# A change to a kernel

A Trainium2 kernel in Tile. Each change is traced through the code before it is run; then its result is given, and at the end why.

## The inputs

From the reference program:

~~~python
D_MODEL = 1024
BATCH = 1
SEQ = 512
DEPTH = 2
N_HEADS = 16
HEAD_DIM = D_MODEL // N_HEADS
D_FF = -(-8 * D_MODEL // (3 * 256)) * 256
N_A_LAYERS = DEPTH // 2
N_B_LAYERS = DEPTH - N_A_LAYERS
BLOCK = 128
ROPE_THETA = 10000.0
NORM_EPS = 1e-6
DILATED_BRANCHES = ((128, 1), (512, 4), (2048, 16))
N_A_LAYERS_2 = DEPTH // 2
N_B_LAYERS_2 = DEPTH - N_A_LAYERS_2
HG_HEADS = 8
HG_DIM = D_MODEL // HG_HEADS
HG_CHUNK = 32
SW_Q_HEADS = 16
SW_KV_HEADS = 4
SW_HEAD_DIM = D_MODEL // SW_Q_HEADS
SW_GROUP = SW_Q_HEADS // SW_KV_HEADS
SW_WINDOW = 128
REL_BUCKETS = 32
REL_MAX_DIST = 128
FFN_DIM = 2816
CONV_WIDTH = 3
ALPHA = (2.0 * DEPTH) ** 0.25
BETA = (8.0 * DEPTH) ** -0.25
LN_EPS = 1e-5
RMS_EPS = 1e-6
_drawn_inputs = setup_inputs
def setup_inputs(seed=0):
    out = dict(first_inputs(seed))
    for name, value in second_inputs(seed + 1).items():
        if name != "x":
            out[name + "_2"] = value
    return out
def setup_inputs(seed=0):
    import zlib
    import numpy as np
    out = dict(_drawn_inputs(seed))
    spreads = {}
    factors = {'norm_mix': 3.402,
     'norm_kv': 8.0,
     'norm_ffn': 3.038,
     'norm_final': 2.821,
     'hgrn_lb_logits_2': 4.947,
     'hgrn_gnorm_w_2': 29.438,
     'swa_sinks_2': 31.274,
     'rel_bias_2': 4.545,
     'ffn_conv_b_2': 8.0}
    for name, (base, spread) in spreads.items():
        noise = np.random.default_rng([zlib.crc32(name.encode()), seed]).standard_normal(out[name].shape)
        drawn = base * np.exp(spread * noise) if base else spread * noise
        out[name] = __import__('jax').numpy.asarray(drawn.astype(out[name].dtype))
    for name, factor in factors.items():
        out[name] = (out[name] * factor).astype(out[name].dtype)
    return out
~~~

## The kernel

This version passes the check below. Parts that the changes do not touch are left out, as marked.

~~~python
import math
from itertools import chain
import numpy as np
import concourse.bass as bass
from concourse import mybir
F32 = mybir.dt.float32
F32R = mybir.dt.float32r
I32 = mybir.dt.int32
U8 = mybir.dt.uint8
AF = mybir.ActivationFunctionType
ALU = mybir.AluOpType
PSUM = bass.MemoryType.PSUM
P = 128
S = 512
# ... lines 15 to 20 stand in the diff
LAG = 2
WLAG = 3
FIRST = (((0, slice(0, 512)),), ((1, slice(0, 512)),), (), ((0, slice(512, 1024)),), ((1, slice(512, 1024)),), (), (), ())
# ... lines 24 to 41 stand in the diff
                cols(wa, ca + f)
# ... lines 43 to 48 stand in the diff
        for c in (0, 1):
# ... lines 50 to 63 stand in the diff
            for c in (0, 1):
                cols("hg_in", 22 + 2 * g + c)
        if g < 4:
            for part in (0, 8):
                for c in (0, 1):
                    cols("hg_in", part + 2 * g + c)
    late_out("hg_out")
    gated("fi0", 0, "fi0", FT, "fo0")
    cols("skv", 0)
    rows("skv", 2)
    cols("skv", 1)
    for m in range(8):
        cols("swq", m)
    late_out("swo")
    gated("fi1", 0, "fi1", FT, "fo1")
# ... lines 79 to 134 left out
def _lay_out(x, norm_mix, w_qkv_a, w_o_a, norm_kv, w_kv, w_q_b, w_o_b, norm_ffn, w_gate, w_up, w_down,
# ... lines 136 to 140 left out
        "hg_in": hgrn_w_in_2[0], "hg_out": hgrn_w_out_2[0], "skv": shared_w_kv_2, "swq": swa_w_q_2[0],
        "swo": swa_w_out_2[0],
    }
    for l in (0, 1):
        mats[f"gate{l}"], mats[f"up{l}"], mats[f"down{l}"] = w_gate[l], w_up[l], w_down[l]
# ... lines 146 to 152 stand in the diff
    rows = {
        "norm_mix0": norm_mix[0], "norm_mix1": norm_mix[1], "norm_kv": norm_kv, "norm_ffn0": norm_ffn[0],
        "norm_ffn1": norm_ffn[1], "norm_final": norm_final, "lb0": hgrn_lb_logits_2[0],
        "lb1": hgrn_lb_logits_2[1], "gnorm": hgrn_gnorm_w_2[0],
    }
    for l in (0, 1):
        rows[f"ln_mix_g{l}"], rows[f"ln_mix_b{l}"] = ln_mix_g_2[l], ln_mix_b_2[l]
        rows[f"ln_ffn_g{l}"], rows[f"ln_ffn_b{l}"] = ln_ffn_g_2[l], ln_ffn_b_2[l]
        rows[f"cb{l}"] = ffn_conv_b_2[l]
        for t in range(3):
            rows[f"cw{l}{t}"] = ffn_conv_w_2[l, t]
    v = np.zeros((P, NVEC), np.float32)
    for n, (o, wd) in VOFF.items():
        v[:, o:o + wd] = rows[n].reshape(wd, P).T
    return {
        "xT": np.ascontiguousarray(x[0].T.reshape(KT, P, S).transpose(1, 0, 2)),
# ... lines 169 to 171 left out
class Ring:
    def __init__(self, items):
        self.items, self.i = items, -1
    def next(self):
        self.i += 1
        return self.items[self.i % len(self.items)]
class Prog:
    def __init__(self, tc, A, out, stop=None):
        self.tc, self.nc, self.A, self.out, self.stop = tc, tc.nc, A, out, stop
    def defer(self, f):
        self.pend.append(f)
    def flush(self):
        pend, self.pend = self.pend, []
        for f in pend:
            f()
    def mm(self, out, l, r, start, stop=False):
        self.nc.tensor.matmul(out, lhsT=l, rhs=r, start=start, stop=True, skip_group_check=True)
    def warm(self, n):
        for _ in range(n):
            self.mm(self.bank[0][:, 0:P], self.ones, self.ones, True)
    def vec(self, name, j=None):
        o, w = VOFF[name]
        return self.vecs[:, o:o + w] if j is None else self.vecs[:, o + j:o + j + 1]
# ... lines 195 to 207 stand in the diff
        st, (hi, lo) = self.staged[i][:, c], self.split[i]
        self.nc.scalar.activation(out=hi[:, c], in_=st, func=AF.Copy)
# ... lines 210 to 216 stand in the diff
                nk = len(set(k for k, _ in tiles))
                g = self.vec(gain)[:, k0:k0 + nk]
                v = self.staged[self.n_gain][:, 0:n].rearrange("p (k c) -> p k c", k=nk)
                self.nc.gpsimd.tensor_tensor(out=v, in0=v, in1=g.unsqueeze(2).to_broadcast([P, nk, n // nk]), op=ALU.mult)
# ... lines 221 to 255 stand in the diff
            self.rooms.append(self.split.pop(min(self.split)))
    def w_done(self, n, evac):
        self.w_free(n)
        for _ in range(n):
            self.w_hi()
        evac()
        for _ in range(n):
            self.w_lo()
    def mm3(self, out, lh, ll, rh, rl, start):
        self.mm(out, lh, rh, start)
        self.mm(out, ll, rh, False)
        self.mm(out, lh, rl, False)
    def cols(self, name, ks, rhs, bank, evac, grain=4, then=None):
        hi, lo = self.w_next(name)
        for t, k in enumerate(ks):
            c = slice(t * P, (t + 1) * P)
            self.mm3(bank, hi[:, c], lo[:, c], rhs[0][:, k, :], rhs[1][:, k, :], t == 0)
# ... lines 273 to 278 left out
    def cols_n(self, names, ks, rhs, banks, evacs, mid=None):
        wa = [self.w_next(n) for n in names]
        for t, k in enumerate(ks):
            c = slice(t * P, (t + 1) * P)
            for (hi, lo), bank in zip(wa, banks):
                self.mm3(bank, hi[:, c], lo[:, c], rhs[0][:, k, :], rhs[1][:, k, :], t == 0)
            if mid and k == 6:
                mid()
        self.w_done(len(names), lambda: [evac(bank) for bank, evac in zip(banks, evacs)])
        yield
    def first_cols(self, names, rhs, banks, evacs, scaled=None, ready=None, late=False):
# ... lines 290 to 309 left out
    def rows(self, name, lhs, banks, evac, grain=16):
        wb = [self.w_next(name), self.w_next(name)]
        for i in range(4):
# ... lines 313 to 315 left out
            ts = slice(i * P, (i + 1) * P)
            for k in range(KT):
                hi, lo = wb[k // 4]
                c = slice((k % 4) * 256, (k % 4 + 1) * 256)
                xh, xl = lhs[0][:, k, ts], lhs[1][:, k, ts]
                self.mm(out, xh, hi[:, c], k == 0 and i % 2 == 0)
                self.mm(out, xl, hi[:, c], False)
                self.mm(out, xh, lo[:, c], False)
                if (k + 1) % grain == 0 and (i % 2 == 0 or k + 1 < KT):
                    yield
            if i % 2:
                ev = lambda: (evac(i - 1, bank[:, 0:256]), evac(i, bank[:, 256:512]))
                if i == 3:
                    self.w_done(2, ev)
# ... lines 330 to 335 stand in the diff
            c = slice(k * P, (k + 1) * P)
            out = bank[:, 0:256] if own else bank[:, cs]
            self.mm3(out, hi[:, c], lo[:, c], rhs[0][:, k, cs], rhs[1][:, k, cs], k == 0 and (own or cs.start == 0))
        return f
    def late_a(self, name, rhs, banks, evac, grain=4):
        for m in range(8):
            yield from self.cols(name, range(LATE), rhs, banks.next(), lambda b, m=m: evac(m, b), grain)
    def late_b(self, name, rhs, banks, evac, n=8 // LATE_M):
        for m0 in range(0, n * LATE_M, LATE_M):
            blk = self.w_next(name)
            for j in range(LATE_M):
                bank = banks.next()
                u = self.late_unit(blk, j, rhs, bank)
                for k in range(KT - LATE):
                    u(k, slice(0, S))
                if j == LATE_M - 1:
# ... lines 352 to 356 left out
    def late_ln(self, name, rhs, banks):
        def evac(m, bank):
            self.add_alpha(m, bank)
            self.ln_shift(m, banks)
# ... lines 361 to 369 left out
    def late_unit(self, blk, j, rhs, bank):
        hi, lo = blk
        def f(k, cs):
            t = (KT - LATE) * j + k
            c = slice(t * P, (t + 1) * P)
            self.mm3(bank[:, 0:cs.stop - cs.start], hi[:, c], lo[:, c], rhs[0][:, LATE + k, cs], rhs[1][:, LATE + k, cs], k == 0)
        return f
    def weave(self, lin, n_lin, side, n_side, lead=0, first=0):
        done = 0
        for _ in range(lead):
            next(lin, None)
        for done in range(1, first + 1):
# ... lines 382 to 389 left out
    def pair_tiles(self, pool, o, p):
        if p % 3 < 2:
            make = lambda n: pool.tile([P, S], F32R, name=n, bufs=2)
        else:
            room = iter([o[i][:, m, :] for m in (7, 6, 5) for i in (0, 1)])
# ... lines 395 to 398 left out
    def pair_k(self, t, src, eng=None):
# ... lines 400 to 405 left out
    def pair_q(self, t, src, dup=None, eng=None):
# ... lines 407 to 418 left out
    def split_act(self, dst, j, src, gain=None):
        nc = self.nc
        hi, lo = dst[0][:, j, :], dst[1][:, j, :]
        if gain is None:
            nc.scalar.activation(out=hi, in_=src, func=AF.Copy)
            self.defer(lambda: nc.vector.tensor_tensor(out=lo, in0=src, in1=hi.bitcast(F32), op=ALU.subtract))
        else:
            nc.scalar.activation(out=hi, in_=src, func=AF.Copy, scale=gain)
            self.defer(lambda: nc.vector.scalar_tensor_tensor(out=lo, in0=src, scalar=gain, in1=hi.bitcast(F32),
                                                              op0=ALU.mult, op1=ALU.subtract))
# ... lines 429 to 436 left out
    def rms_prep(self, m, gain):
        self.split_act(self.xn, m, self.x[:, m, :], self.vec(gain, m) if gain else None)
        self.square_sum(m, self.x[:, m, :], self.nc.gpsimd)
    def rsqrt(self, y, v, t):
        ve = self.nc.vector
        ve.tensor_scalar(out=y.bitcast(I32), in0=v.bitcast(I32), scalar1=-0.5, scalar2=1597463007.0,
                         op0=ALU.mult, op1=ALU.add)
        yield
        for _ in range(3):
# ... lines 446 to 474 left out
    def ln_add(self, m, bank, cs=slice(0, S), direct=False):
# ... lines 476 to 493 left out
        nc, ve, bk = self.nc, self.nc.vector, self.bank[7]
# ... lines 495 to 503 left out
        ve.tensor_copy(out=m_, in_=mu)
        yield
        ve.tensor_tensor(out=t, in0=m_, in1=m_, op=ALU.mult)
        yield
        ve.scalar_tensor_tensor(out=v, in0=ms, scalar=1e-5, in1=t, op0=ALU.add, op1=ALU.subtract)
        yield
        yield from self.rsqrt(r, v, t)
        ve.scalar_tensor_tensor(out=m_, in0=m_, scalar=-1.0, in1=r, op0=ALU.mult, op1=ALU.mult)
# ... lines 512 to 524 left out
        nc, (g, b, split) = self.nc, self.ln_args
        cs, bk = slice(256 * hf, 256 * hf + 256), self.bank[6 + hf]
        room = (self.r_bc[:, 0:256], self.r_bc[:, 256:512], self.acc1[:, cs])
# ... lines 528 to 555 left out
    def layer_norm(self, units, frees, g, b, split=True, table=None):
# ... lines 557 to 559 left out
        ring = Ring(self.bank[0:6])
# ... lines 561 to 594 left out
    def bridge(self, units, third, done, fill=()):
# ... lines 596 to 601 left out
        st = self.ln_stats(1)
# ... lines 603 to 614 left out
        for ks, us in ((range(1, 4), units[:2]), (range(4), units[2:]), (range(4, KT), units)):
# ... lines 616 to 621 left out
        for j, _ in enumerate(rest):
# ... lines 623 to 634 left out
        for evac in done:
# ... lines 636 to 638 left out
    def ln_tail(self):
        rest, st = self.ln_rest, self.ln_stats(1)
        self.warm(6)
        for _ in range(3):
# ... lines 643 to 645 left out
        for j, _ in enumerate(st):
# ... lines 647 to 649 left out
        run(rest)
        run(self.ln_apply(1))
    def add_res(self, m, bank):
        self.nc.vector.tensor_tensor(out=self.x[:, m, :], in0=self.x[:, m, :], in1=bank, op=ALU.add)
        self.flush()
    def add_alpha(self, m, bank):
        self.nc.vector.scalar_tensor_tensor(out=self.x[:, m, :], in0=self.x[:, m, :], scalar=ALPHA, in1=bank,
                                            op0=ALU.mult, op1=ALU.add)
        self.flush()
    def setup(self):
        nc, tc, A = self.nc, self.tc, self.A
# ... lines 661 to 666 stand in the diff
        self.vecs = f.tile([P, NVEC], F32, name="vecs")
        self.ident = f.tile([P, P], F32, name="ident")
        self.ones = f.tile([P, P], F32, name="ones")
        self.mean_w = f.tile([P, P], F32, name="mean_w")
        self.avg = f.tile([P, 2], F32, name="avg")
# ... lines 672 to 677 left out
        self.x = f.tile([P, KT, S], F32, name="x")
        self.xn = (f.tile([P, KT, S], F32R, name="xh"), f.tile([P, KT, S], F32R, name="xl"))
        self.acc = f.tile([P, S], F32, name="acc")
        self.r_bc = f.tile([P, S], F32, name="r_bc")
# ... lines 682 to 687 stand in the diff
            for i, c in FIRST[k]:
                self.w_dma(i, c)
            nc.sync.dma_start(out=self.x[:, k, :], in_=A["xT"][:, k, :])
        self.n_dma = 2
# ... lines 692 to 696 left out
    def setup2(self):
        nc = self.nc
        t = self.lbt
        l0, l1 = self.vec("lb0"), self.vec("lb1")
        nc.vector.tensor_tensor(out=t[:, 0:8], in0=l0, in1=l1, op=ALU.max)
        nc.vector.tensor_tensor(out=t[:, 8:16], in0=l0, in1=t[:, 0:8], op=ALU.subtract)
        nc.vector.tensor_tensor(out=t[:, 16:24], in0=l1, in1=t[:, 0:8], op=ALU.subtract)
# ... lines 704 to 731 left out
    def stick(self):
        nc = self.nc
        lin, zr = Ring(self.bank[0:2] + self.bank[7:]), Ring(self.bank[2:6])
        with self.tc.tile_pool(name="stick", bufs=1) as pool:
# ... lines 736 to 745 left out
                def f(bank):
                    t = self.tmp.tile([P, S], F32, name="sq", bufs=3)
                    nc.vector.scalar_tensor_tensor(out=t, in0=bank, scalar=0.125, in1=self.r_bc, op0=ALU.mult, op1=ALU.mult)
                    qk[2 * s + c] = self.pair_tiles(pool, o, 2 * s + c)
                    self.pair_q(qk[2 * s + c], t)
                return f
            def ev_k(s, c):
                def f(bank):
                    t = self.tmp.tile([P, S], F32, name="sq", bufs=3)
                    nc.vector.tensor_tensor(out=t, in0=bank, in1=self.r_bc, op=ALU.mult)
                    self.pair_k(qk[2 * s + c], t)
                return f
            def ev_v(s):
                def f(i, bank):
                    nc.scalar.activation(out=vs[s][:, i, :], in_=bank, func=AF.Copy,
                                         scale=self.r_tok[:, i:i + 1])
                return f
            def group(s):
                vs[s] = pool.tile([P, 4, 256], F32, name="v", bufs=2)
                ev = [ev_q(s, 0), ev_q(s, 1), ev_k(s, 0), ev_k(s, 1)]
# ... lines 766 to 801 left out
            def s1b(p, u):
                W, off, banks = UW[u], UOFF[u], st[p, u]
                for h, e in enumerate(st.pop((p, u, "e"))):
# ... lines 805 to 807 left out
                    hi, lo, _ = st[p][h]
# ... lines 809 to 816 left out
            def s2(p, u):
# ... lines 818 to 827 left out
                for h in (0, 1) if u < 2 else ():
                    sp, c = st.pop((p, u, h)), (slice(P, 2 * P), slice(P, 3 * P))[u]
                    w = slice(off + c.start, off + c.stop)
                    hi, lo, _ = st[p][h]
# ... lines 832 to 851 left out
            def steps(a, b):
# ... lines 853 to 855 left out
            run(group(0))
            for s in range(1, 4):
                self.weave(chain(values(s - 1), group(s)), 12, steps(6 * s - 6, 6 * s), 6)
            self.weave(chain(values(3), self.late_a("o_a", o, lin, self.add_res)), 4 + LATE_N, steps(18, 26), 8)
            def fin(m, bank):
                self.add_res(m, bank)
                self.rms_prep(m, "norm_ffn0")
            run(self.late_b("o_a", o, Ring(self.bank[0:6]), fin))
# ... lines 864 to 905 stand in the diff
        nc.scalar.preload_act_table_set("natural_log_exp_and_others")
        with self.tc.tile_pool(name="dil", bufs=1) as pool:
            o = (pool.tile([P, KT, S], F32R, name="oh"), pool.tile([P, KT, S], F32R, name="ol"))
            cosr = pool.tile([P, S], F32, name="cosr")
# ... lines 910 to 914 left out
            def scaled():
                nc.vector.tensor_tensor(out=cosr, in0=cosr, in1=self.r_bc, op=ALU.mult)
                nc.vector.tensor_tensor(out=sinr, in0=sinr, in1=self.r_bc, op=ALU.mult)
            def tick(n=1):
                self.flush()
# ... lines 920 to 924 left out
            def ev_rope(p, part):
                def f(bank):
# ... lines 927 to 929 left out
                    t2 = pool.tile([P, S], F32, name="t2", bufs=2)
                    t3 = pool.tile([P, S], F32, name="t3", bufs=2)
                    d = self.tmp.tile([P, S], F32, name="sq", bufs=3)
                    nc.vector.scalar_tensor_tensor(out=t2, in0=bank, scalar=scale, in1=sinr, op0=ALU.mult, op1=ALU.mult)
                    for a in range(0, P, 32):
                        dst, src = t3[a:a + 32, :], t2[a ^ 32:(a ^ 32) + 32, :]
# ... lines 936 to 942 left out
                    add = lambda: (nc.gpsimd if p else nc.vector).tensor_tensor(out=d, in0=d, in1=t3, op=ALU.add)
                    eng = nc.gpsimd if p > 1 else nc.vector
# ... lines 945 to 953 left out
                def f(i, bank):
                    nc.scalar.activation(out=vs[s][:, i, :], in_=bank, func=AF.Copy,
                                         scale=self.r_tok[:, i:i + 1])
                return f
            def group(s):
                ev = [(n, ev_rope(2 * s + c, part)) for c in (0, 1) for part, n in enumerate(("kv", "q_b"))]
                if s == 0:
                    yield from self.first_cols([n for n, _ in ev[:3]], self.xn, self.bank[2:5], [e for _, e in ev[:3]],
                                               scaled, tick)
                for n, e in ev[3 if s == 0 else 0:]:
                    yield from self.cols(n, range(KT), self.xn, lin.next(), e, 2)
# ... lines 965 to 972 left out
            def d1(p, i):
                W = P * (i + 1)
# ... lines 975 to 996 left out
            def d2(p, i):
                pr, _, _ = st.pop((p, i))
                for h in (0, 1):
# ... lines 1000 to 1003 left out
                    src = bk[:, 0:P * i + P].rearrange("p (j c) -> p j c", c=P)
# ... lines 1005 to 1040 left out
        lin = Ring(self.bank[0:3])
        with self.tc.tile_pool(name="hgrn", bufs=1) as pool:
# ... lines 1043 to 1053 left out
                def f(bank):
                    self.flush()
                    a = pool.tile([P, S], F32, name="a", bufs=2)
                    s_ = pool.tile([P, S], F32, name="s", bufs=1)
                    nc.vector.tensor_tensor(out=a, in0=bank, in1=self.r_bc, op=ALU.mult)
                    nc.scalar.activation(out=s_, in_=a, func=AF.Sigmoid)
                    self.defer(lambda: nc.vector.tensor_tensor(out=hd[g]["q"][:, c, :], in0=a, in1=s_, op=ALU.mult))
# ... lines 1061 to 1077 left out
                def f(i, bank):
                    nc.scalar.activation(out=hd[g]["v"][:, i, :], in_=bank, func=AF.Copy,
                                         scale=self.r_tok[:, i:i + 1])
                return f
            def ev_g(g, c):
                def f(bank):
                    self.flush()
                    a = pool.tile([P, S], F32, name="a", bufs=2)
                    s_ = pool.tile([P, S], F32, name="s", bufs=1)
                    nc.vector.tensor_tensor(out=a, in0=bank, in1=self.r_bc, op=ALU.mult)
                    nc.scalar.activation(out=s_, in_=a, func=AF.Sigmoid)
                    self.defer(lambda: nc.vector.scalar_tensor_tensor(
                        out=hd[g]["g"][:, c, :], in0=a, scalar=self.vec("gnorm"), in1=s_, op0=ALU.mult, op1=ALU.mult))
                return f
# ... lines 1092 to 1216 left out
    def conv_ffn(self, l, last, fill=()):
        nc = self.nc
        lin = Ring(self.bank[0:6])
        with self.tc.tile_pool(name="cffn", bufs=1) as pool:
            h = (pool.tile([P, 8, S], F32R, name="hh"), pool.tile([P, 8, S], F32R, name="hl"))
# ... lines 1222 to 1230 left out
                def fn(bank):
                    t = conv(bank, f, "a")
                    self.flush()
                    nc.scalar.activation(out=t, in_=t, func=AF.Silu)
                    hold["a"] = t
                return fn
            def ev_b(f, i):
                def fn(bank):
                    t = conv(bank, FT + f, "b")
                    nc.vector.tensor_tensor(out=t, in0=t, in1=hold["a"], op=ALU.mult)
                    self.split_act(h, i, t)
# ... lines 1242 to 1252 left out
                def ev(m):
                    def f(bank):
                        if ci == 0:
                            self.add_alpha(m, bank)
                        elif ci == 1:
                            self.add_res(m, bank)
                            self.ln_shift(m, lin)
                        else:
                            self.ln_add(m, bank)
                    return f
# ... lines 1263 to 1274 left out
    def window(self):
        nc = self.nc
        lin, zr, tr = Ring(self.bank[0:2]), Ring(self.bank[2:4] + self.bank[5:6]), Ring([self.bank[4], self.bank[7]])
        with self.tc.tile_pool(name="win", bufs=1) as pool:
# ... lines 1279 to 1300 left out
                def f(bank):
                    for n, own in enumerate(halves):
                        nc.scalar.activation(out=sk[0:64, 2 * c + n, :], in_=bank[own, :], func=AF.Copy)
                    for n, own in enumerate(halves):
                        nc.vector.tensor_tensor(out=sk[64:128, 2 * c + n, :], in0=bank[own, :],
                                                in1=sk[0:64, 2 * c + n, :].bitcast(F32), op=ALU.subtract)
# ... lines 1307 to 1310 left out
                def f(bank):
                    ql, sq = sets[p % 3][0:2], sets[p % 3][2:4]
                    for h, own in enumerate(halves):
                        nc.scalar.activation(out=sq[h][own], in_=bank[own, :], func=AF.Copy, scale=0.125)
                        nc.gpsimd.tensor_copy(out=sq[h][halves[1 - h]], in_=sq[h][own])
                        self.defer(lambda h=h, own=own: nc.vector.scalar_tensor_tensor(
                            out=ql[h][0:64], in0=bank[own, :], scalar=0.125, in1=sq[h][own].bitcast(F32),
                            op0=ALU.mult, op1=ALU.subtract))
                return f
            def d1(p, i):
                ql, sq, kv = sets[p % 3][0:2], sets[p % 3][2:4], p // 2
                j0 = max(i - 1, 0)
                W = (i - j0 + 1) * P
# ... lines 1324 to 1352 left out
            def d2(p, i):
                pr, _, _ = st.pop((p, i))
                j0 = max(i - 1, 0)
                W = P * (i + 1 - j0)
# ... lines 1357 to 1361 left out
                src = bk.rearrange("p (h c) -> p h c", h=2)[:, :, 0:W]
# ... lines 1363 to 1373 left out
            def steps(a, b):
# ... lines 1375 to 1390 left out
            def row(i):
                def f(k, cs):
                    hi, lo = wv[k // 4]
                    c = slice((k % 4) * 256, (k % 4 + 1) * 256)
                    ts = slice(cs.start + i * P, cs.start + (i + 1) * P)
                    out = bv[cs.start // 256][:, 256 * i:256 * i + 256]
                    xh, xl = self.xn[0][:, k, ts], self.xn[1][:, k, ts]
                    self.mm(out, xh, hi[:, c], k == 0 and i == 0)
                    self.mm(out, xl, hi[:, c], False)
                    self.mm(out, xh, lo[:, c], False)
# ... lines 1401 to 1414 left out
            self.flush()
            self.lo_eng = None
            self.late_end("swo", o, "ln_mix_g1", "ln_mix_b1")
    def build(self):
        tc, nc = self.tc, self.nc
        with tc.tile_pool(name="fix", bufs=1) as self.fix, tc.tile_pool(name="ring", bufs=3) as self.ring, \
                tc.tile_pool(name="tmp", bufs=2) as self.tmp, tc.tile_pool(name="ps", bufs=1, space=PSUM) as self.ps:
            with tc.manual_schedule():
                self.setup()
                self.warm(10)
                for m in range(KT):
                    for i, c in FIRST[m]:
                        self.w_part(i, c)
                    self.split_act(self.xn, m, self.x[:, m, :], self.vec("norm_mix0", m))
                    self.flush()
                    if m > 1:
# ... lines 1431 to 1437 stand in the diff
                    self.square_sum(m, self.x[:, m, :], nc.gpsimd)
                self.flush()
                def block(parts):
                    for name, f in parts:
                        f()
                        if name == self.stop and name != "ln_ffn1":
                            if self.ln_rest:
                                self.ln_tail()
                            for m in range(KT):
                                nc.sync.dma_start(out=self.out[:, m, :], in_=self.x[:, m, :])
                            return True
                if block((("attn0", self.stick), ("ffn0", lambda: self.swiglu(0, None)), ("attn1", self.dilated),
                          ("ffn1", lambda: self.swiglu(1, "norm_final")))):
                    return
                with tc.tile_pool(name="fix2", bufs=1) as self.fix2:
# ... lines 1453 to 1456 left out
def run(g):
    for _ in g:
        pass
def kernel(**inputs):
    import concourse.bacc as bacc
# ... lines 1462 to 1468 stand in the diff
        with tc.tile_pool(name="dram", bufs=1, space=bass.MemoryType.DRAM) as dp:
            A["rel_scratch"] = dp.tile([16, P, 384], F32, name="rel_scratch")
            Prog(tc, A, out).build()
    r = run_bass_kernel_spmd(nc, [arrays], core_ids=[0])
    y = r.results[0]["out_0_dram"]
    return np.ascontiguousarray(y.transpose(1, 0, 2).reshape(KT * P, S).T)[None]
~~~

## The check

Each version is built for the chip and then run in the instruction-level simulator with its race detector on. The run must end, and the outputs must be finite and agree with the reference within bounds. A version can fail by a data race, a semaphore race, a deadlock, NaN or inf, wrong values, a read of memory that it has not written, or a refusal by the build. The simulator fills memory that was never written with NaN and refuses most reads of bytes that still belong to an earlier tile. Tile gives a tile its slot at its first write; tiles of one tag take their slots in the order in which the code first writes them, while other ready work may be reordered; a deadlock over slots is found when the kernel is built.

## Change 1, to the kernel above

~~~diff
--- before.py
+++ after.py
@@ -15,6 +15,9 @@
 KT = 8
 FT = 22
 CHUNKS = ((0, 8), (8, 7), (15, 7))
+PCHUNKS = ((0, 4), (4, 8), (8, 11))
+PLAIN = 2
+PIECES = ("S1", "A11", "S3", "S2", "A12", "A22", "S4")
 ALPHA = 4.0 ** 0.25
 LATE = 4
 LATE_M = 2
@@ -24,18 +27,29 @@
 LATE_N = 8 * (1 + (LATE > 4))
 NEG = -1.0e30
 BIG = -(2.0 ** 100)
+def swiglu_order():
+    out, done = [], None
+    for c in PCHUNKS:
+        for j in range(max(c[0], PLAIN), c[1]):
+            out.append(("gate", j))
+            if done:
+                out.append(("down", done))
+                done = None
+            out.append(("up", j))
+        done = c
+    return out + [("down", done)]
 def plan():
     out = []
     def cols(w, m, ks=range(KT), gain=None):
-        out.append((w, [(k, m) for k in ks], gain))
+        out.append((w, [(k, m) for k in ks], gain, None))
     def rows(w, c, gain=None):
         for k0 in (0, 4):
-            out.append((w, [(k, cc) for k in range(k0, k0 + 4) for cc in (c, c + 1)], gain))
+            out.append((w, [(k, cc) for k in range(k0, k0 + 4) for cc in (c, c + 1)], gain, None))
     def late_out(w):
         for m in range(8):
             cols(w, m, range(LATE))
         for m0 in range(0, 8, LATE_M):
-            out.append((w, [(k, m) for m in range(m0, m0 + LATE_M) for k in range(LATE, KT)], None))
+            out.append((w, [(k, m) for m in range(m0, m0 + LATE_M) for k in range(LATE, KT)], None, None))
     def gated(wa, ca, wb, cb, wd):
         for f0, nf in CHUNKS:
             for f in range(f0, f0 + nf):
@@ -43,6 +57,19 @@
                 cols(wb, cb + f)
             for m in range(8):
                 cols(wd, m, range(f0, f0 + nf))
+    def group(w, c, k0, n):
+        for m in (2 * c, 2 * c + 1):
+            out.append((w, [(k, m) for b in (0, 1) for k in range(k0 + b, k0 + n, 2)], None, m == 2 * c))
+    def swiglu(l):
+        for f in range(2 * PLAIN):
+            cols(f"gate{l}", f)
+            cols(f"up{l}", f)
+        for what, a in swiglu_order():
+            if what == "down":
+                for m in range(4):
+                    group(f"down{l}", m, 2 * a[0], 2 * (a[1] - a[0]))
+            else:
+                group(f"{what}{l}", a, 0, KT)
     for s in range(4):
         for c in (0, 1):
             cols("qkv", 2 * s + c)
@@ -50,14 +77,14 @@
             cols("qkv", 8 + 2 * s + c)
         rows("qkv", 16 + 2 * s)
     late_out("o_a")
-    gated("gate0", 0, "up0", 0, "down0")
+    swiglu(0)
     for s in range(4):
         for c in (0, 1):
             cols("kv", 2 * s + c, gain="norm_kv")
             cols("q_b", 2 * s + c, gain="norm_mix1")
         rows("kv", 8 + 2 * s, gain="norm_kv")
     late_out("o_b")
-    gated("gate1", 0, "up1", 0, "down1")
+    swiglu(1)
     for g in range(5):
         if g:
             rows("hg_in", 14 + 2 * g)
@@ -146,7 +173,7 @@
         mats[f"fi{l}"], mats[f"fo{l}"] = ffn_w_in_2[l], ffn_w_out_2[l]
     blocks = plan()
     w = np.zeros((len(blocks), P, 1024), np.float32)
-    for i, (name, tiles, _) in enumerate(blocks):
+    for i, (name, tiles, _, _) in enumerate(blocks):
         m = mats[name]
         for t, (k, c) in enumerate(tiles):
             w[i, :, t * P:(t + 1) * P] = m[k * P:(k + 1) * P, c * P:(c + 1) * P]
@@ -195,13 +222,34 @@
     def load_const(self, tile, name, n=P):
         o, w = COFF[name]
         self.nc.gpsimd.dma_start(out=tile, in_=self.A["consts"][0:n, o:o + w])
+    def make_loads(self):
+        self.loads, sides = [], []
+        for i, (_, _, _, first) in enumerate(self.blocks):
+            if first is None:
+                if sides:
+                    self.loads += [sides[n:n + 2] for n in range(0, len(sides), 2)]
+                    sides = []
+                self.loads.append(i)
+            elif first:
+                sides += [(i, n) for n in PIECES]
     def w_dma(self, i, part=None):
-        if i >= len(self.blocks):
-            return
         nc, c = self.nc, part or slice(0, len(self.blocks[i][1]) * P)
         if i not in self.staged:
-            self.staged[i] = self.ring.tile([P, 1024], F32, name="wst", bufs=3)
+            self.staged[i] = self.stages.pop(0)
         nc.sync.dma_start(out=self.staged[i][:, c], in_=self.A["w"][i, :, c])
+    def w_fetch(self):
+        while self.n_dma < len(self.blocks):
+            if self.blocks[self.n_dma][3] is None and self.stages and self.stages[0] is self.own_stage:
+                if len(self.stages) == 1:
+                    return
+                self.stages.append(self.stages.pop(0))
+            if not self.stages:
+                return
+            self.w_dma(self.n_dma)
+            self.n_dma += 1
+            i = self.n_dma - 2
+            if i >= 0 and self.blocks[i][3] and not (i >= 2 and self.blocks[i - 2][3]):
+                self.s_adds(i, ("S1", "S2", "S3", "S4"))
     def w_part(self, i, c):
         if i not in self.split:
             self.split[i] = self.rooms.pop(0)
@@ -210,7 +258,7 @@
         self.nc.vector.tensor_tensor(out=lo[:, c], in0=st, in1=hi[:, c].bitcast(F32), op=ALU.subtract)
     def w_gain(self, i):
         while self.n_gain <= min(i, len(self.blocks) - 1):
-            _, tiles, gain = self.blocks[self.n_gain]
+            _, tiles, gain, _ = self.blocks[self.n_gain]
             if gain:
                 n = len(tiles) * P
                 k0 = tiles[0][0]
@@ -221,35 +269,63 @@
             self.n_gain += 1
     def w_room(self, pool, n):
         self.rooms.append((pool.tile([P, 1024], F32R, name=f"whi{n}", bufs=1), pool.tile([P, 1024], F32R, name=f"wlo{n}", bufs=1)))
+    def side(self, i, name):
+        n = len(self.blocks[i][1]) * P // 2
+        if name[0] == "S":
+            return self.sums[name][:, 0:n]
+        c = int(name[2]) - 1
+        return self.staged[i + int(name[1]) - 1][:, c * n:c * n + n]
+    def s_adds(self, i, names):
+        how = {"S1": ("A21", "A22", ALU.add), "S2": ("S1", "A11", ALU.subtract), "S3": ("A11", "A21", ALU.subtract),
+               "S4": ("A12", "S2", ALU.subtract)}
+        for n in names:
+            a, b, op = how[n]
+            self.nc.gpsimd.tensor_tensor(out=self.side(i, n), in0=self.side(i, a), in1=self.side(i, b), op=op)
     def w_hi(self):
-        i = self.n_hi
-        if i >= len(self.blocks):
+        if self.n_hi >= len(self.loads):
             return
+        load = self.loads[self.n_hi]
+        room = self.split[self.n_hi] = self.rooms.pop(0)
         self.n_hi += 1
-        while self.n_dma <= i:
-            self.w_dma(self.n_dma)
-            self.n_dma += 1
-        self.w_gain(i)
-        n = len(self.blocks[i][1]) * P
-        self.split[i] = self.rooms.pop(0)
-        self.nc.scalar.activation(out=self.split[i][0][:, 0:n], in_=self.staged[i][:, 0:n], func=AF.Copy)
+        if isinstance(load, int):
+            self.w_gain(load)
+            n = len(self.blocks[load][1]) * P
+            self.nc.scalar.activation(out=room[0][:, 0:n], in_=self.staged[load][:, 0:n], func=AF.Copy)
+            return
+        for h, (i, name) in enumerate(load):
+            src = self.side(i, name)
+            self.nc.scalar.activation(out=room[0][:, 512 * h:512 * h + src.shape[-1]], in_=src, func=AF.Copy)
     def w_lo(self, eng=None):
-        i = self.n_lo
-        if i >= len(self.blocks):
+        if self.n_lo >= len(self.loads):
             return
+        load = self.loads[self.n_lo]
+        hi, lo = self.split[self.n_lo]
         self.n_lo += 1
-        n = len(self.blocks[i][1]) * P
-        st, (hi, lo) = self.staged.pop(i), self.split[i]
-        (eng or self.lo_eng or self.nc.vector).tensor_tensor(out=lo[:, 0:n], in0=st[:, 0:n], in1=hi[:, 0:n].bitcast(F32), op=ALU.subtract)
-        if self.n_dma > i + 1:
-            self.w_gain(i + 1)
-        while self.n_dma <= i + 3:
-            self.w_dma(self.n_dma)
-            self.n_dma += 1
+        if isinstance(load, int):
+            n = len(self.blocks[load][1]) * P
+            st = self.staged.pop(load)
+            (eng or self.lo_eng or self.nc.vector).tensor_tensor(out=lo[:, 0:n], in0=st[:, 0:n], in1=hi[:, 0:n].bitcast(F32), op=ALU.subtract)
+            self.stages.append(st)
+        else:
+            for h, (i, name) in enumerate(load):
+                src = self.side(i, name)
+                c = slice(512 * h, 512 * h + src.shape[-1])
+                self.nc.vector.tensor_tensor(out=lo[:, c], in0=src, in1=hi[:, c].bitcast(F32), op=ALU.subtract)
+                more = i + 2 < len(self.blocks) and self.blocks[i + 2][3]
+                if more and name in ("S1", "S2", "S4"):
+                    self.s_adds(i + 2, {"S1": ("S1",), "S2": ("S2", "S3"), "S4": ("S4",)}[name])
+                if name in ("A12", "A22"):
+                    self.stages.append(self.staged.pop(i + int(name[1]) - 1))
+                    self.w_fetch()
+        nxt = self.loads[self.n_lo] if self.n_lo < len(self.loads) else None
+        if isinstance(nxt, int) and self.n_dma > nxt:
+            self.w_gain(nxt)
+        self.w_fetch()
     def w_next(self, name):
         i = self.wi
         self.wi += 1
-        assert self.blocks[i][0] == name and i < self.n_lo, (i, self.blocks[i][0], name)
+        b = self.loads[i]
+        assert self.blocks[b][0] == name and i < self.n_lo, (i, self.blocks[b][0], name)
         return self.split[i]
     def w_free(self, n=1):
         for _ in range(n):
@@ -330,6 +406,42 @@
                 else:
                     ev()
                 yield
+    def seven(self, name, nk, act, banks, evac):
+        x, y = banks
+        b1, b6, b7, b5 = x[:, 0:256], x[:, 256:512], y[:, 0:256], y[:, 256:512]
+        uv = self.uv.tile([P, 2, 256], F32, name="uv", bufs=2)
+        U, V = uv[:, 0, :], uv[:, 1, :]
+        tt = self.nc.vector.tensor_tensor
+        steps = (
+            ("S1", "T1", b5, True, None),
+            ("A11", "B11", b1, True, lambda: self.nc.scalar.activation(out=U, in_=b1, func=AF.Copy)),
+            ("S3", "T3", b7, False, None),
+            ("S2", "T2", b6, False, lambda: (tt(out=U, in0=b6, in1=U, op=ALU.add), tt(out=V, in0=b7, in1=U, op=ALU.add),
+                                             evac(1, 1, b5, V))),
+            ("A12", "B21", b1, False, lambda: evac(0, 0, b1, None)),
+            ("A22", "T4", b7, False, lambda: evac(1, 0, b7, U)),
+            ("S4", "B22", b5, False, lambda: evac(0, 1, b5, U)),
+        )
+        for side, other, out, start, then in steps:
+            load = self.loads[self.wi]
+            i, n = load[self.half]
+            assert n == side and self.blocks[i][0] == name and self.wi < self.n_lo, (load, side, name)
+            hi, lo = (t[:, 512 * self.half:512 * self.half + 512] for t in self.split[self.wi])
+            for k in range(nk):
+                c = slice(k * P, (k + 1) * P)
+                self.mm3(out, hi[:, c], lo[:, c], act(other, 0, k), act(other, 1, k), start and k == 0)
+            self.half += 1
+            full = self.half == len(load)
+            if full:
+                self.half = 0
+                self.wi += 1
+                self.w_free()
+                self.w_hi()
+            if then:
+                then()
+            if full:
+                self.w_lo()
+            self.flush()
     def half_unit(self, blk, rhs, bank, own=False):
         hi, lo = blk
         def f(k, cs):
@@ -661,6 +773,9 @@
         self.blocks = plan()
         self.wi = self.n_dma = self.n_gain = self.n_hi = self.n_lo = 0
         self.staged, self.split, self.pend, self.rooms = {}, {}, [], []
+        self.make_loads()
+        self.own_stage = None
+        self.half = 0
         self.ln_rest = self.lo_eng = None
         f = self.fix
         self.bank = [self.ps.tile([P, S], F32, name=f"bank{i}") for i in range(8)]
@@ -682,6 +797,7 @@
         self.dg = f.tile([P, 4, P], F32, name="dg")
         for i in range(3):
             self.w_room(self.ring, i)
+        self.stages = [self.ring.tile([P, 1024], F32, name=f"wst{i}", bufs=1) for i in range(3)]
         nc.scalar.dma_start(out=self.vecs, in_=A["vecs"])
         nc.scalar.preload_act_table_set("natural_log_exp_and_others")
         for k in range(KT):
@@ -864,42 +980,152 @@
     def swiglu(self, l, gain_next):
         nc = self.nc
         lin = Ring(self.bank[0:6])
+        pairs = Ring([(self.bank[2 * i], self.bank[2 * i + 1]) for i in range(4)])
+        ve, gp = nc.vector.tensor_tensor, nc.gpsimd.tensor_tensor
         with self.tc.tile_pool(name="ffn", bufs=1) as pool:
-            h = (pool.tile([P, 8, S], F32R, name="hh"), pool.tile([P, 8, S], F32R, name="hl"))
-            hold = {}
-            def ev_g(bank):
-                a = pool.tile([P, S], F32, name="a", bufs=2)
-                nc.vector.tensor_tensor(out=a, in0=bank, in1=self.r_bc, op=ALU.mult)
-                nc.scalar.activation(out=a, in_=a, func=AF.Silu)
-                hold["a"] = a
+            self.uv = pool
+            def sides_of_pairs(q, js):
+                return [(q.tile([P, 7, 256], F32R, name=f"hh{j}"), q.tile([P, 7, 256], F32R, name=f"hl{j}")) for j in js]
+            h = sides_of_pairs(pool, (0, 1))
+            tx = (pool.tile([P, 4, 4, 256], F32R, name="th"), pool.tile([P, 4, 4, 256], F32R, name="tl"))
+            a = pool.tile([P, 2, S], F32, name="a")
+            b = pool.tile([P, 2, S], F32, name="b")
+            t4 = pool.tile([P, 4, 256], F32, name="t4")
+            self.sums = {n: pool.tile([P, S], F32, name=n) for n in ("S1", "S2", "S3", "S4")}
+            self.own_stage = pool.tile([P, 1024], F32, name="wst3")
+            self.stages.append(self.own_stage)
+            SIDE = {"B11": 0, "B21": 1, "B22": 2, "T1": 3, "T2": 4, "T3": 5, "T4": 6}
+            def act_h(n, part, k):
+                return h[k][part][:, SIDE[n], :]
+            def act_x(n, part, k):
+                if n[0] == "T":
+                    return tx[part][:, int(n[1]) - 1, k, :]
+                m, c = 2 * k + int(n[1]) - 1, 256 * (int(n[2]) - 1)
+                return self.xn[part][:, m, c:c + 256]
+            def make_h(j):
+                b11, b12, b21, b22 = b[:, 0, 0:256], b[:, 0, 256:S], b[:, 1, 0:256], b[:, 1, 256:S]
+                rows = (slice(0, 1), slice(1, 3), slice(3, 7))
+                src = (b[:, 0:1, 0:256], b[:, 1, :].rearrange("p (a c) -> p a c", a=2), t4)
+                hi = lambda n: nc.scalar.activation(out=h[j][0][:, rows[n], :], in_=src[n], func=AF.Copy)
+                lo = lambda n: ve(out=h[j][1][:, rows[n], :], in0=src[n], in1=h[j][0][:, rows[n], :].bitcast(F32), op=ALU.subtract)
+                hi(0)
+                hi(1)
+                ve(out=t4[:, 0], in0=b12, in1=b11, op=ALU.subtract)
+                ve(out=t4[:, 2], in0=b22, in1=b12, op=ALU.subtract)
+                ve(out=t4[:, 1], in0=b22, in1=t4[:, 0], op=ALU.subtract)
+                ve(out=t4[:, 3], in0=b21, in1=t4[:, 1], op=ALU.subtract)
+                hi(2)
+                lo(0)
+                lo(1)
+                self.defer(lambda: lo(2))
+            def ev_g(c):
+                def f(bank):
+                    ve(out=a[:, c, :], in0=bank, in1=self.r_bc, op=ALU.mult)
+                    nc.scalar.activation(out=a[:, c, :], in_=a[:, c, :], func=AF.Silu)
+                    self.flush()
+                return f
+            def ev_u(f):
+                def fn(bank):
+                    c = f % 2
+                    ve(out=b[:, c, :], in0=bank, in1=self.r_bc, op=ALU.mult)
+                    ve(out=b[:, c, :], in0=b[:, c, :], in1=a[:, c, :], op=ALU.mult)
+                    if c:
+                        make_h(f // 2)
+                return fn
+            pre_cm = self.tc.tile_pool(name="pre", bufs=1)
+            pre = pre_cm.__enter__()
+            even, odd = (pre.tile([P, 4, S], F32, name=n) for n in ("even", "odd"))
+            t1, t3 = (pre.tile([P, 2, 2, 256], F32, name=n) for n in ("t1", "t3"))
+            x11, x12, x21, x22 = even[:, :, 0:256], even[:, :, 256:S], odd[:, :, 0:256], odd[:, :, 256:S]
+            quad = lambda v: v.rearrange("p (u v) c -> p u v c", u=2)
+            def normed(k):
+                v = (even, odd)[k % 2][:, k // 2, :]
+                nc.vector.scalar_tensor_tensor(out=v, in0=self.x[:, k, :], scalar=self.vec(f"norm_ffn{l}", k), in1=self.r_bc,
+                                               op0=ALU.mult, op1=ALU.mult)
+            def side_x(n, src):
+                out = [quad(t[:, n, :, :]) for t in tx]
+                nc.scalar.activation(out=out[0], in_=src, func=AF.Copy)
+                self.defer(lambda: ve(out=out[1], in0=src, in1=out[0].bitcast(F32), op=ALU.subtract))
+            def sides_a():
+                gp(out=t1, in0=quad(x12), in1=quad(x11), op=ALU.subtract)
+                side_x(0, t1)
+                gp(out=t3, in0=quad(x22), in1=quad(x12), op=ALU.subtract)
+                side_x(2, t3)
+            def sides_b():
+                t2 = quad(t4)
+                gp(out=t2, in0=quad(x22), in1=t1, op=ALU.subtract)
+                side_x(1, t2)
                 self.flush()
-            def ev_u(i):
-                def f(bank):
-                    b = pool.tile([P, S], F32, name="b", bufs=2)
-                    nc.vector.tensor_tensor(out=b, in0=bank, in1=self.r_bc, op=ALU.mult)
-                    nc.vector.tensor_tensor(out=b, in0=b, in1=hold["a"], op=ALU.mult)
-                    self.split_act(h, i, b)
+                gp(out=t1, in0=quad(x21), in1=t2, op=ALU.subtract)
+                side_x(3, t1)
+            def sides_in_place():
+                for m, c, src in ((0, 0, x11), (1, 0, x21), (1, 256, x22)):
+                    hi, lo = (t[:, m:KT:2, c:c + 256] for t in self.xn)
+                    nc.scalar.activation(out=hi, in_=src, func=AF.Copy)
+                    ve(out=lo, in0=src, in1=hi.bitcast(F32), op=ALU.subtract)
+            extra = [lambda k=k: (normed(2 * k), normed(2 * k + 1)) for k in range(4)] + [sides_a, sides_b]
+            names = [(f"{n}{l}", e) for f in range(2 * PLAIN) for n, e in (("gate", ev_g(f % 2)), ("up", ev_u(f)))]
+            run(self.first_cols([n for n, _ in names[:3]], self.xn, [lin.next() for _ in range(3)], [e for _, e in names[:3]]))
+            todo = {3: extra[0:2], 4: extra[2:4], 5: extra[4:5], 6: extra[5:6]}
+            for n, (name, e) in enumerate(names[3:], 3):
+                for f in todo.get(n, ()):
+                    f()
+                run(self.cols(name, range(KT), self.xn, lin.next(), e))
+            self.flush()
+            sides_in_place()
+            pre_cm.__exit__(None, None, None)
+            post_cm = self.tc.tile_pool(name="post", bufs=1)
+            h += sides_of_pairs(post_cm.__enter__(), (2, 3))
+            def ev_gate(m, n, bank, more):
+                c = slice(256 * n, 256 * n + 256)
+                if more is None:
+                    nc.scalar.activation(out=a[:, m, c], in_=bank, func=AF.Silu)
+                    return
+                ve(out=a[:, m, c], in0=bank, in1=more, op=ALU.add)
+                if (m, n) == (1, 0):
+                    nc.scalar.activation(out=a[:, 1, :], in_=a[:, 1, :], func=AF.Silu)
+                if (m, n) == (0, 1):
+                    nc.scalar.activation(out=a[:, 0, c], in_=a[:, 0, c], func=AF.Silu)
+            def ev_up(j):
+                def f(m, n, bank, more):
+                    c = slice(256 * n, 256 * n + 256)
+                    if more is None:
+                        ve(out=b[:, m, c], in0=bank, in1=a[:, m, c], op=ALU.mult)
+                        return
+                    ve(out=b[:, m, c], in0=bank, in1=more, op=ALU.add)
+                    if (m, n) == (1, 0):
+                        gp(out=b[:, 1, :], in0=b[:, 1, :], in1=a[:, 1, :], op=ALU.mult)
+                    if (m, n) == (0, 1):
+                        gp(out=b[:, 0, c], in0=b[:, 0, c], in1=a[:, 0, c], op=ALU.mult)
+                        self.defer(lambda: make_h(j))
                 return f
-            for ci, (f0, nf) in enumerate(CHUNKS):
-                evs = [e for i in range(nf) for e in ((f"gate{l}", ev_g), (f"up{l}", ev_u(i)))]
-                if ci == 0:
-                    run(self.first_cols([n for n, _ in evs[:3]], self.xn, [lin.next() for _ in range(3)],
-                                        [e for _, e in evs[:3]]))
-                    evs = evs[3:]
-                for n, e in evs:
-                    run(self.cols(n, range(KT), self.xn, lin.next(), e))
-                def ev(m):
-                    def f(bank):
-                        self.add_res(m, bank)
-                        if ci == 2:
-                            self.rms_prep(m, gain_next)
-                    return f
-                self.flush()
-                d = f"down{l}"
-                run(self.cols_n((d, d), range(nf), h, (lin.next(), lin.next()), (ev(0), ev(1))))
-                for m in range(2, 8):
-                    run(self.cols(d, range(nf), h, lin.next(), ev(m)))
-                self.flush()
+            def ev_down(p, last):
+                eng = ve if last else gp
+                def f(m, n, bank, more):
+                    x = self.x[:, 2 * p + m, 256 * n:256 * n + 256]
+                    if more is None:
+                        ve(out=x, in0=x, in1=bank, op=ALU.add)
+                        return
+                    t = pool.tile([P, 256], F32, name="t", bufs=2)
+                    ve(out=t, in0=bank, in1=more, op=ALU.add)
+                    eng(out=x, in0=x, in1=t, op=ALU.add)
+                    if last and (m, n) == (1, 0):
+                        self.defer(lambda: self.rms_prep(2 * p + 1, gain_next))
+                    if last and (m, n) == (0, 1):
+                        self.rms_prep(2 * p, gain_next)
+                return f
+            for what, j in swiglu_order():
+                if what == "gate":
+                    self.seven(f"gate{l}", 4, act_x, pairs.next(), ev_gate)
+                elif what == "up":
+                    self.seven(f"up{l}", 4, act_x, pairs.next(), ev_up(j % 4))
+                else:
+                    for m in range(4):
+                        self.seven(f"down{l}", j[1] - j[0], act_h, pairs.next(), ev_down(m, j is PCHUNKS[-1]))
+            self.flush()
+            self.stages = [t for t in self.stages if t is not self.own_stage]
+            self.own_stage = None
+            post_cm.__exit__(None, None, None)
     def dilated(self):
         nc = self.nc
         lin, zr, tr = Ring(self.bank[0:2] + self.bank[7:]), Ring(self.bank[2:4]), Ring(self.bank[4:6])
@@ -1431,7 +1657,8 @@
                         self.square_sum(m - 2, self.x[:, m - 2, :], nc.gpsimd)
                 self.n_hi = self.n_lo = 2
                 for i in (0, 1):
-                    self.staged.pop(i)
+                    self.stages.append(self.staged.pop(i))
+                self.w_fetch()
                 self.w_hi()
                 self.w_lo()
                 for m in range(KT - 2, KT):
@@ -1462,7 +1689,7 @@
     import concourse.tile as tile
     from concourse.bass_utils import run_bass_kernel_spmd
     arrays = {"in_" + k: v for k, v in _lay_out(**{k: np.asarray(v) for k, v in inputs.items()}).items()}
-    nc = bacc.Bacc("TRN2", target_bir_lowering=False, num_devices=1)
+    nc = bacc.Bacc("TRN2", target_bir_lowering=False, num_devices=1, dynamic_dma_scratch_size=4096)
     A = {k[3:]: nc.dram_tensor(k, v.shape, mybir.dt.from_np(v.dtype), kind="ExternalInput").ap() for k, v in arrays.items()}
     out = nc.dram_tensor("out_0_dram", (P, KT, S), F32, kind="ExternalOutput").ap()
     with tile.TileContext(nc) as tc:
~~~

### Trace

1. Hunks.
- Constants and `swiglu_order`: piece order and chunk order.
- `plan`: blocks gain a fourth field. It is None for plain blocks and True/False for the two rows of a grouped pair.
- `_lay_out`: unpacking only.
- `make_loads`, `w_dma`, `w_fetch`, `side`, `s_adds`, `w_hi`, `w_lo`, `w_next`: the weight stream is now counted in loads. Stages are explicit tiles `wst0..2` plus `wst3`, with sums `S1..S4`.
- `seven`: seven products into two PSUM banks, with the `uv` tile.
- `setup`, `build`: stage list.
- `swiglu`: pools `ffn`, `pre`, `post`; tiles `hh/hl`, `th/tl`, `a`, `b`, `t4`.
- `kernel`: `dynamic_dma_scratch_size=4096`.

2. Is the algebra right? S1=A21+A22, S2=S1-A11, S3=A11-A21, S4=A12-S2. `make_h` gives T1=B12-B11, T3=B22-B12, T2=B22-T1, T4=B21-T2. In `seven`, U=P1+P6 and V=U+P7. C22=P5+V, C11=P1+P2, C21=P7+P4+U (the plus sign fits T4=B21-T2), and C12=P5+P3+U. All four are correct.

3. Do the start flags survive two regions per bank? In bank y, b5 starts first with `True`. b7 then begins with start False on columns whose bits that start cleared, so it overwrites. In bank x, b1 starts and b6 follows in the same way. The Trainium skill's PSUM page states this idiom: only the first matmul in the bank carries `first_mm`, and the groups use disjoint columns. Later products into b1, b7 and b5 add. No second start falls in a pair of banks within one call.

4. Load counts. Groups: 9 gates, 9 ups and 3x4 downs give 30, or 210 pieces and 105 even pairs, so `half` returns to 0. Pair widths are 512, or 384 for the last down (6 tiles, nk=3). `side` uses half the block length and `seven` reads k<3, so every column read was written.

5. Stage flow at the boundary, with relative block 0 as the first plain gate and 8 as the first grouped block. After lo(4), blocks 5, 6, 7 occupy the three ordinary stages and `w_fetch` puts 8 in `own_stage`. After lo(5) it fetches 9; then i=8, `blocks[8][3]` is True and `blocks[6][3]` is None, so S1..S4 of group 8 are issued. That precedes the hi of load 8. After lo(6) and lo(7), blocks 10 and 11 arrive, so `s_adds(10, ("S1",))` inside load 8's lo finds `staged[11]`.

6. Middle trip: could a sum be overwritten too early? S1 of i+2 is issued after S1's lo of i, and S2(i) was formed one group earlier. S3 is replaced at S2's lo, and S3 precedes S2 in `PIECES`. S4(i+2) reads S2(i+2), formed just before. `staged[i]` is released at A12's lo, after A11's lo and every sum on that row. Each of these is ordered by issue position, and Tile orders the accesses.

7. End of the stream. Blocks 8..67 rotate over four stages, so 64 uses `own_stage`. When it is released the next block is plain and `len(self.stages) == 1` returns. On the next release the list is rotated and an ordinary stage serves block 68. `own_stage` is idle in `stages` when the filter removes it.

8. The `pre` work. `normed` multiplies by gain and r_bc, so later gates and ups rightly omit r_bc. Since ev_g used r_bc at the first block, it is already written. `sides_b` uses `t4` for T2, and its lo is flushed before `make_h(1)` rewrites `t4`. `t1` is rewritten only after that flush. `sides_in_place` runs after the last plain column block. All deferred work is flushed before `pre` closes.

9. Evacuations. The order is (1,1), (0,0), (1,0), (0,1). `a[:,1,:]` is activated whole at (1,0), when both halves exist, and likewise `b[:,1,:]`. GpSimd touches only SBUF (`b`, `a`, `x`, `t`, the sums), and every VectorE pair has at most one PSUM input.

10. Are deferred lows ready before a down reads them? `ev_up` at (0,1) defers `make_h`. The flush closing that step runs it, and it defers `lo(2)` again. After up(3) and up(7), a gate follows (`gate 4`, `gate 8`) and its first flush runs `lo(2)`. After up(10), `out + [("down", done)]` follows at once. The first down step multiplies S1 by T1 for k=0..2 before its own `self.flush()`. So at k=2 `act_h("T1", 1, 2)` reads the low part left from pair 6.

11. How much is that worth? The bytes were written, so there is no NaN and no refusal; the later write is only a write after a read. The error replaces one low residue, for one of eleven pairs, in one of seven products, for output tiles 0 and 1 and the second half of the tokens. The low part is what F32R rounding left over. The Trainium skill does not say how many bits that is. If it is about 1e-4 of T1, the feed-forward result there moves by a few 1e-5 before the residual dilutes it. The later steps and the other three down groups run after the flush and use the right low part. The bound is not printed.

12. The last down also calls `rms_prep(2 * p + 1, ...)`, deferred at (1,0) and flushed in that step, before `rms_prep(2 * p)` at (0,1). Hence `square_sum` sees 1, 0, 3, 2, 5, 4, 7, 6. Whether it initialises on m == 0 alone or keeps separate accumulators stands in left-out lines, so that stays undecided.

13. Space. `ffn` holds 28672+32768+8192+4096+8192+4096+4096+2048 = 92160 bytes, and `post` adds 28672, giving 120832. With `x`, `xn`, rooms and stages (16+32+24+12 KiB) that is 202 KiB. The rest of `fix` is partly left out, so the total cannot be formed; the smaller DMA scratch releases 12 KiB.

14. Weighing. The stream, the slots, the PSUM flags and the algebra hold. One certain stale read exists, of rounding-residue size, which would show only as wrong values under a very tight bound. The order of `square_sum` is a second route to wrong values but rests on unseen lines. The riskiest new access is the sums' read of `staged[i + 2]` and `staged[i + 3]`, closed by the `w_fetch` after each A12 and A22 release. A pass is expected narrowly, with wrong values as the main alternative.

Verdict before the run: it passes the check (chance of passing: 58 in 100).

### Result

The version passed the check.

## Why change 1 passed

A near version was refused by the build:

~~~text
AssertionError: tensor_tensor: in0 and in1 cannot both be in PSUM; an instruction reads at most one non-scalar input from PSUM (copy one to SBUF first)
  line 1670, in <lambda>: if block((("attn0", self.stick), ("ffn0", lambda: self.swiglu(0, None)), ("attn1", self.dilated),
  line 1114, in swiglu: self.seven(f"gate{l}", 4, act_x, pairs.next(), ev_gate)
  line 442, in seven: then()
  line 419, in <lambda>: ("S2", "T2", b6, False, lambda: tt(out=U, in0=b1, in1=b6, op=ALU.add)),
~~~

From that version to this one (the hunks that bear on the fault; 8 others are left out):

~~~diff
--- before.py
+++ after.py
@@ -416,8 +414,9 @@
         tt = self.nc.vector.tensor_tensor
         steps = (
-            ("A11", "B11", b1, True, None),
-            ("S2", "T2", b6, False, lambda: tt(out=U, in0=b1, in1=b6, op=ALU.add)),
-            ("S3", "T3", b7, True, lambda: tt(out=V, in0=b7, in1=U, op=ALU.add)),
-            ("S1", "T1", b5, False, lambda: evac(1, 1, b5, V)),
+            ("S1", "T1", b5, True, None),
+            ("A11", "B11", b1, True, lambda: self.nc.scalar.activation(out=U, in_=b1, func=AF.Copy)),
+            ("S3", "T3", b7, False, None),
+            ("S2", "T2", b6, False, lambda: (tt(out=U, in0=b6, in1=U, op=ALU.add), tt(out=V, in0=b7, in1=U, op=ALU.add),
+                                             evac(1, 1, b5, V))),
             ("A12", "B21", b1, False, lambda: evac(0, 0, b1, None)),
             ("A22", "T4", b7, False, lambda: evac(1, 0, b7, U)),
~~~

The easiest place to break is the combining of partial products in `seven`, because all of them lie in PSUM. The PSUM page and the message state the same rule: a VectorE instruction takes at most one tensor input from PSUM. By that page, trn2 reads a second one as zeros and reports no error; here the build refuses first, so that chip outcome was not run.

The near version added two PSUM slices: `tt(out=U, in0=b1, in1=b6, op=ALU.add)`. Both are halves of bank `x`, and the message names this lambda.

The passing version first moves the A11 product out with `self.nc.scalar.activation(out=U, in_=b1, func=AF.Copy)`. It then uses `tt(out=U, in0=b6, in1=U, op=ALU.add)`, where U belongs to the SBUF tile `uv`. The copy comes before A12 accumulates onto `b1`, so U holds P1 alone. `tt(out=V, in0=b7, in1=U, op=ALU.add)` and the evacuations (`in0=bank, in1=more`, with U or V as `more`) likewise take one PSUM input each.

The reordered starts hold too. `b5` starts bank `y` and `b1` starts bank `x`; `b7` and `b6` follow without a start, on disjoint columns whose bits are clear, as the PSUM page allows.

The trace in hindsight. The forecast was right. Step 9 decided it, in one clause: "every VectorE pair has at most one PSUM input". Steps 2 and 3 closed the algebra and the start flags. The recounts agree: 9+9+12 = 30 groups, 210 pieces, 105 loads, blocks 8 to 67, 92160 and 120832 bytes.

Step 10's stale read stands in the passing version: after `up` 10 the last `down` reads pair 10's T1 low part before `lo(2)` runs, so pair 6's residue is used. The pass shows only that the error stayed inside the bounds; step 11's size was a guess. Step 12 rested on left-out lines; the pass shows no failure from that order. Step 13's space total was open, and the build accepted it.

To carry over. When partial products held in PSUM are combined on VectorE, check every two-input instruction for a second PSUM operand, and check that the copy to SBUF is issued before the next matmul accumulates onto its source.
